# A change to a kernel

A Trainium2 kernel in Tile. Each change is traced through the code before it is run; then its result is given, and at the end why.

## The inputs

From the reference program:

~~~python
D_MODEL = 2048
BATCH = 1
SEQ = 512
DEPTH = 1
DEC_BATCH = 8
DEC_SEQ = 4
PAST_LEN = 1024
PAGE_SIZE = 128
HEAD_DIM = 128
N_HEADS = D_MODEL // HEAD_DIM
NSA_HEADS = N_HEADS // 2
FOX_HEADS = N_HEADS - NSA_HEADS
NSA_KV_HEADS = NSA_HEADS // 4
NSA_GROUP = NSA_HEADS // NSA_KV_HEADS
NSA_WIDTH = NSA_HEADS * HEAD_DIM
FOX_WIDTH = FOX_HEADS * HEAD_DIM
MIX_WIDTH = NSA_WIDTH + FOX_WIDTH
CMP_BLOCK = 32
SEL_BLOCK = 64
SEL_TOPK = 16
WINDOW = 512
Q_BLOCK = 128
FORCED_SCORE = 1e4
RMS_EPS = 1e-6
IN_SPLITS = (NSA_WIDTH, 6 * NSA_KV_HEADS * HEAD_DIM, 3 * NSA_HEADS, NSA_WIDTH,
             FOX_WIDTH, FOX_WIDTH, FOX_WIDTH, FOX_HEADS, FOX_WIDTH)
IN_COLS = sum(IN_SPLITS)
kernel_name = 'nsa_fox_parallel_heads_step'
_drawn_inputs = setup_inputs
def setup_inputs(seed: int = 0) -> dict:
    key = jax.random.key(seed)
    ks = jax.random.split(key, 16)
    f32 = jnp.float32
    n_pages = PAST_LEN // PAGE_SIZE
    n_used = DEC_BATCH * n_pages
    n_pool = (5 * n_used + 3) // 4
    w_buf = min(WINDOW, PAST_LEN)
    nrm = jax.random.normal
    x_prompt = nrm(ks[0], (BATCH, SEQ, D_MODEL), f32)
    x_sample = nrm(ks[1], (DEC_BATCH, DEC_SEQ, D_MODEL), f32)
    cache_nsa_kv = nrm(ks[2], (DEPTH, n_pool, PAGE_SIZE, 4, NSA_KV_HEADS, HEAD_DIM), f32)
    cache_fox_kv = nrm(ks[3], (DEPTH, n_pool, PAGE_SIZE, 2, FOX_HEADS, HEAD_DIM), f32)
    cache_fox_logf = jax.nn.log_sigmoid(2.0 + nrm(ks[4], (DEPTH, n_pool, PAGE_SIZE, FOX_HEADS), f32))
    state_nsa_win = nrm(ks[5], (DEPTH, DEC_BATCH, w_buf, 2, NSA_KV_HEADS, HEAD_DIM), f32)
    page_table = jax.random.permutation(ks[6], n_pool)[:n_used].reshape(DEC_BATCH, n_pages).astype(jnp.int32)
    norm_in = 1.0 + 0.01 * nrm(ks[7], (DEPTH, D_MODEL), f32)
    w_in = nrm(ks[8], (DEPTH, D_MODEL, IN_COLS), f32) * D_MODEL ** -0.5
    b_gate = 0.1 * nrm(ks[9], (DEPTH, 3 * NSA_HEADS), f32)
    b_forget = 2.0 + 0.1 * nrm(ks[10], (DEPTH, FOX_HEADS), f32)
    cmp_pe = 0.1 * nrm(ks[11], (DEPTH, 2, CMP_BLOCK, HEAD_DIM), f32)
    cmp_w = nrm(ks[12], (DEPTH, 2, CMP_BLOCK, HEAD_DIM, HEAD_DIM), f32) * (CMP_BLOCK * HEAD_DIM) ** -0.5
    w_out = nrm(ks[13], (DEPTH, MIX_WIDTH, D_MODEL), f32) * MIX_WIDTH ** -0.5
    norm_final = 1.0 + 0.01 * nrm(ks[14], (D_MODEL,), f32)
    return {'x_prompt': x_prompt, 'x_sample': x_sample, 'cache_nsa_kv': cache_nsa_kv,
            'cache_fox_kv': cache_fox_kv, 'cache_fox_logf': cache_fox_logf,
            'state_nsa_win': state_nsa_win, 'page_table': page_table,
            'norm_in': norm_in, 'w_in': w_in, 'b_gate': b_gate, 'b_forget': b_forget,
            'cmp_pe': cmp_pe, 'cmp_w': cmp_w, 'w_out': w_out, 'norm_final': norm_final}
def setup_inputs(seed=0):
    import zlib
    import numpy as np
    out = dict(_drawn_inputs(seed))
    spreads = {}
    factors = {'norm_in': 5.581, 'b_gate': 7.805, 'norm_final': 31.033, 'cmp_pe': 4.721}
    for name, (base, spread) in spreads.items():
        noise = np.random.default_rng([zlib.crc32(name.encode()), seed]).standard_normal(out[name].shape)
        drawn = base * np.exp(spread * noise) if base else spread * noise
        out[name] = __import__('jax').numpy.asarray(drawn.astype(out[name].dtype))
    for name, factor in factors.items():
        out[name] = (out[name] * factor).astype(out[name].dtype)
    return out
~~~

## The kernel

This version passes the check below. Parts that the changes do not touch are left out, as marked.

~~~python
from contextlib import ExitStack, contextmanager
import concourse.bass as bass
import concourse.tile as tile
from concourse import mybir
from concourse._compat import with_exitstack
F32 = mybir.dt.float32
F32R = mybir.dt.float32r
I32 = mybir.dt.int32
AF = mybir.ActivationFunctionType
OP = mybir.AluOpType
AX = mybir.AxisListType
P = 128
NEG = -1e30
SCALE = 128.0 ** -0.5
D = 2048
KT = 16
SEQ = 512
NB = 8
NT = 4
TOK = 544
# ... lines 21 to 31 left out
class Clock:
    HOP = 0.25
    def __init__(self):
        self.t = dict(pe=0.0, dve=0.0, act=0.0, pool=0.0, sp=0.0)
        self.bus = self.ring = 0.0
        self.slot, self.wr, self.rd, self.plane, self.parts = {}, {}, {}, {}, {}
        self.end = 0.0
        self.stall = {}
        self.who = ""
    def key(self, ap):
        n = ap.tensor.name
        return (n, ap.offset // self.plane[n]) if n in self.plane else self.slot.get(n)
    def keys(self, ap):
        k, part = self.key(ap), self.parts.get(ap.tensor.name)
# ... lines 46 to 51 left out
    def ready(self, ap):
        return max(max(self.wr.get(k, (0.0, 0))[0], self.rd.get(k, (0.0, 0))[0]) for k in self.keys(ap)) + self.HOP
    def cost(self, eng, op, out, ins, accum):
        if eng == "pe":
# ... lines 56 to 64 left out
        if eng == "act":
            return 0.19 + 0.00081 * n + (0.19 if accum else 0.0)
        if eng == "dve" and op == "transpose":
            return 0.15 + n * 0.00105
        if eng == "dve":
# ... lines 70 to 72 left out
    def note(self, eng, op, a, k):
        aps = [x for x in a if isinstance(x, bass.AP)] + [k[n] for n in ("in_", "bias", "scale") if isinstance(k.get(n), bass.AP)]
        outs = []
        if "out" in k:
            outs.append(k["out"])
        else:
            outs.append(aps.pop(0))
        accum = k.get("accum_out")
        if accum is not None:
            outs.append(accum)
        start = self.t[eng]
        reads = [s for x in aps for s in self.keys(x)]
        writes = [s for x in outs for s in self.keys(x)]
        for s in reads:
            w = self.wr.get(s)
            if w:
                start = max(start, w[0] + (self.HOP if w[1] != eng else 0.0))
        for s in writes:
            for d in (self.wr, self.rd):
                w = d.get(s)
                if w and not ("dma" in op and w[1] == "dma"):
# ... lines 94 to 99 stand in the diff
                self.t[eng] = start = start + (1.04 if "indirect" in op else 0.75)
            else:
                self.ring = start = max(start, self.ring) + 0.47
                self.t[eng] += 0.06
            size = 4.0 * max(x.shape[0] * elems(x) for x in outs)
            self.bus = max(self.bus, start + 0.65) + size / 320e3
            end = self.bus + 1.0
            eng = "dma"
        else:
# ... lines 109 to 114 stand in the diff
        for s in writes:
            if s:
                self.wr[s] = (end, eng)
class Engine:
    def __init__(self, clock, eng, name):
        self.clock, self.eng, self.name = clock, eng, name
    def __getattr__(self, op):
        fn = getattr(self.eng, op)
        def call(*a, **k):
            self.clock.note(self.name, op, a, k)
            return fn(*a, **k)
        return call
class Engines:
    def __init__(self, nc, clock):
        self.nc = nc
        for attr, name in (("tensor", "pe"), ("vector", "dve"), ("scalar", "act"), ("gpsimd", "pool"), ("sync", "sp")):
            setattr(self, attr, Engine(clock, getattr(nc, attr), name))
    def __getattr__(self, n):
        return getattr(self.nc, n)
class Tiles:
    def __init__(self, clock, pl, name):
        self.clock, self.pl, self.name, self.count = clock, pl, name, {}
    def tile(self, shape, dtype, name, tag=None, bufs=1):
        tag = tag or name
        t = self.pl.tile(shape, dtype, name=name, tag=tag, bufs=bufs)
        n = self.count.get(tag, 0)
        self.count[tag] = n + 1
        self.clock.slot[t.tensor.name] = (self.name, tag, n % bufs)
        return t
    def free_at(self, tag, bufs, ahead=0):
        k = (self.name, tag, (self.count.get(tag, 0) + ahead) % bufs)
        return max(self.clock.wr.get(k, (0.0, 0))[0], self.clock.rd.get(k, (0.0, 0))[0])
class Streams:
    AHEAD = 0.5
    def __init__(self, clock):
        self.clock = clock
        self.items = []
        self.flags = set()
        self.left = {"tr": 2, "nat": 2}
    def add(self, gen, front=False, filler=False):
# ... lines 155 to 157 left out
        else:
            self.items.append(s)
    def pump(self):
        c = self.clock
        moved = again = False
        while True:
            again = False
            for s in list(self.items):
# ... lines 166 to 172 left out
                c.end = now
                c.who = s["gen"].__name__
                try:
                    r = next(s["gen"])
                except StopIteration:
                    self.items.remove(s)
                    c.who = ""
                    continue
                c.who = ""
# ... lines 182 to 184 left out
                elif isinstance(r, tuple):
                    s["flags"] = r
                elif isinstance(r, list):
                    s["at"] = max(c.ready(x) for x in r)
                elif callable(r):
                    s["test"] = r
                elif not s["filler"]:
                    s["at"] = c.end
            if not again:
                return moved
    def take(self, n=1):
        yield lambda: self.left["tr"] >= n and all(self.psum.free_at("tr", 2, i) + 0.1 <= self.clock.t["pe"] for i in range(n))
# ... lines 197 to 204 left out
    def until(self, done):
        idle = 0
        while not done():
# ... lines 208 to 210 left out
            self.clock.t["pe"] += 0.1
            self.clock.stall["idle"] = self.clock.stall.get("idle", 0.0) + 0.1
# ... lines 213 to 222 left out
def trunk_step(ctx, tc, x_prompt, x_sample, cache_nsa_kv, cache_fox_kv, cache_fox_logf, state_nsa_win,
# ... lines 224 to 226 left out
    clock = Clock()
    nc = Engines(tc.nc, clock)
# ... lines 229 to 231 left out
    def tile_pool(name, **kw):
        with tc.tile_pool(name=name, bufs=1, **kw) as pl:
            yield Tiles(clock, pl, name)
# ... lines 235 to 240 left out
    S = Streams(clock)
    S.psum = psum
    flags = S.flags
    def scratch(name, shape):
        ap = nc.dram_tensor(name, shape, F32, kind="Internal").ap()
        clock.plane[ap.tensor.name] = elems(ap)
# ... lines 247 to 250 left out
    m_scr = scratch("scr_m", [16, P, TOK])
    z_scr = scratch("scr_z", [32, P, TOK])
# ... lines 253 to 260 left out
    def con_rows(*parts):
        rows = dict(t=[[0, 4], [0, 8], [1, 4]], h=[[0, 4], [1, 8], [0, 4]], b=[[1, 4], [0, 8], [0, 4]],
                    k=[[32, 4], [16, 2], [0, 4], [1, 4]], i8=[[1, 8]], i14=[[1, 14]], nb=[[1, 8], [0, 4]], nt=[[0, 8], [1, 4]],
                    n32=[[32, 32]], jj=[[1, SEQ]], rel=[[-P, 4], [32, 16]], sel=[[4, 4], [0, 8], [1, 4]])
        n = 0
        for part, names in zip(parts, (("t", "h", "b", "k"), ("i8", "i14", "nb", "nt", "n32", "rel", "sel"), ("jj",))):
            a = n
            for name in names:
# ... lines 269 to 271 left out
                iota(part[:, n - a:n - a + w], rows[name], dict(i14=1, rel=31).get(name, 0), 0)
# ... lines 273 to 282 left out
    def cp(out, in_, scale=1.0):
        nc.scalar.activation(out, in_, AF.Copy, scale=scale)
# ... lines 285 to 289 left out
    def split(*parts):
        for hi, lo, src, *sc in parts:
            cp(hi, src, *sc)
# ... lines 293 to 299 left out
    def mm(out, a, b, start=True, stop=True):
        nc.tensor.matmul(out, a, b, start=start, stop=stop, skip_group_check=True)
# ... lines 302 to 308 left out
    tri_le = cst.tile([P, P], F32, name="tri_le")
    nc.vector.tensor_scalar(tri_le, jp, 0.0, None, op0=OP.is_ge)
# ... lines 311 to 314 left out
    ones = cst.tile([P, P], F32, name="ones")
    nc.vector.memset(ones, 1.0)
    bias32 = cst.tile([P, 32], F32, name="bias32")
    w_0 = []
    h_hi = keep.tile([P, KT, TOK], F32R, name="h_hi")
    h_lo = keep.tile([P, KT, TOK], F32R, name="h_lo")
    def by_rows(t):
        clock.parts[t.tensor.name] = (KT * TOK, TOK)
        return t
    by_rows(h_hi), by_rows(h_lo)
# ... lines 325 to 327 left out
    lf_p = keep.tile([P, 4, 8], F32, name="lf_p")
# ... lines 329 to 331 left out
    rsb = keep.tile([P, TOK], F32, name="rsb")
    tiles = []
    raws, wsp, later = {}, {}, []
    W_RAW, W_AHEAD = 4, 2
    def w_dma(m):
# ... lines 337 to 339 left out
        spec = tiles[t]
        raws[m] = raw = wts.tile([P, 4, P], F32, name="raw", bufs=W_RAW)
        src = spec["w"]
        ld = src.shape[-1]
        c = spec.get("rows", (0, 1, 2, 3))[c]
        for (col, n, at) in spec["cols"]:
# ... lines 346 to 353 left out
    def w_split(m, part):
# ... lines 355 to 357 left out
        n = tiles[t]["m"]
        raw = raws[m][:, :, :n]
        if part == 0:
            wsp[m] = [wts.tile([P, 4, P], F32R, name=w, bufs=W_AHEAD + 1) for w in ("whi", "wlo")]
            cp(wsp[m][0][:, :, :n], raw)
        else:
            low(*(x[:, :, :n] for x in wsp[m]), raw)
            del raws[m]
            w_dma(m + W_RAW)
    def run_tiles(t0, t1):
        for t in range(t0, t1):
            spec = tiles[t]
            if t == 0:
                S.need("begun")
            if t - 2 >= 0:
                S.need(f"post{t - 2}")
            n = spec["m"]
            zt = stg.tile([P, TOK], F32, name="zt", bufs=2)
            cuts = spec.get("cuts", ((0, HALF), (HALF, TOK)))
            ps = [psum.tile([P, b - a], F32, name="pz", tag="pz", bufs=2) for a, b in cuts]
            if t >= n_in:
                spec["post"].ahead()
            for c in range(4):
                m = t * 4 + c
                if t == 0:
                    S.need(*[f"x{c * 4 + kk}" for kk in range(4)])
                    for hf, cut in enumerate(cuts):
                        sl = slice(*cut)
                        for b in (h_hi, h_lo):
                            for kk in range(4):
                                mm(ps[hf][kk * 32:kk * 32 + 32], w_0[0][:, m * 4 + kk], b[:, c * 4 + kk, sl].bitcast(F32),
                                   c == 0 and b is h_hi, c == 3 and b is h_lo)
                            S.pump()
                    w_split(m + W_AHEAD, 0)
                    w_split(m + W_AHEAD, 1)
                    if c == 3:
                        for hf, cut in enumerate(cuts):
                            cp(zt[:, slice(*cut)], ps[hf])
                        flags.add("t0")
                    S.pump()
                    continue
                hi, lo = wsp.pop(m)
                if "rows" in spec:
                    S.need(*[f"h{spec['rows'][c] * 4 + kk}" for kk in range(4)])
                for hf, cut in enumerate(cuts):
                    sl = slice(*cut)
                    for kk in range(4):
                        k = spec.get("rows", (0, 1, 2, 3))[c] * 4 + kk
                        mm3(ps[hf][:n], (hi[:, kk, :n], lo[:, kk, :n]), (h_hi[:, k, sl], h_lo[:, k, sl]),
                            c == 0 and kk == 0, c == 3 and kk == 3)
# ... lines 408 to 416 stand in the diff
            def post(t=t, spec=spec, zt=zt):
                yield [zt]
                if t == 1:
                    yield "rsb"
                    nc.vector.tensor_tensor(zt, zt, rsb, op=OP.mult)
                yield from spec["post"](zt)
                flags.add(f"post{t}")
            S.add(post(), front=True)
            S.pump()
    def store_natural(zt, dst_p, dst_s, keep_at=None):
        yield from S.take_nat()
        nat = stg.tile([P, TOK // 32, 32], F32, name="nat", bufs=2)
        yield [nat]
        nc.vector.transpose(nat.rearrange("p t f -> p (t f)"), zt)
        yield
        by_token = lambda ap, at, row, q: dram(ap, at + q * 32, [[row, 32], [32 * row, SEQ // 32], [1, 32]])
        for q in range(4):
            rows = nat[q * 32:q * 32 + 32]
            nc.sync.dma_start(by_token(*dst_p, q), rows[:, :SEQ // 32])
            if len(dst_s.ap) == 4:
                nc.sync.dma_start(dram(dst_s, q * 32, list(dst_s.ap)[1:]), rows[:, SEQ // 32])
            if keep_at is not None:
                nc.sync.dma_start(by_token(n_scr, keep_at * SEQ * P, P, q), rows[:, :SEQ // 32])
        if len(dst_s.ap) == 3:
            nc.sync.dma_start(dst_s, nat[:, SEQ // 32])
# ... lines 442 to 452 left out
    def post_qn(h):
        def f(zt):
            nc.sync.dma_start(z_scr[h], zt)
# ... lines 456 to 458 left out
    def post_nkv(slot, kvh):
        def f(zt):
            if slot in (2, 4):
                nc.sync.dma_start(z_scr[28 + (slot - 2) + kvh], zt)
            yield from store_natural(zt, *dst_nsa(slot, kvh), {0: 12 + kvh, 1: 14 + kvh, 3: 8 + kvh, 5: 10 + kvh}.get(slot))
            flags.add(f"nkv{slot}{kvh}")
        return f
    def post_qf(h):
        def f(zt):
            nc.sync.dma_start(z_scr[8 + h], zt)
            nc.vector.tensor_scalar(qs_f[:, h, :], zt[:, SEQ:TOK], SCALE, None, op0=OP.mult)
# ... lines 470 to 472 left out
    def post_kf(h):
        def f(zt):
            nc.sync.dma_start(z_scr[16 + h], zt)
            nc.vector.tensor_copy(ks_f[:, h, :], zt[:, SEQ:TOK])
            yield from store_natural(zt, *dst_fox(h, 0))
            flags.add(f"k{h}")
        return f
    def post_vf(h):
        def f(zt):
            yield from store_natural(zt, *dst_fox(h, 1), h)
            flags.add(f"v{h}")
        return f
    def post_gf(zt):
        yield from S.take()
        ps = tr_tile([P, 5, 32])
        for i in range(5):
            m = P if i < 4 else 32
            mm(ps[:m, i, :], zt[:, i * P:i * P + m], w_0[1])
        flags.add("post0")
        yield "rsb"
# ... lines 493 to 497 left out
        for i in range(5):
            m = P if i < 4 else 32
            nc.vector.scalar_tensor_tensor(z[:m, i, :], ps[:m, i, :], rs[:m, i:i + 1], bias32[:m], op0=OP.mult, op1=OP.add)
# ... lines 501 to 513 left out
        ef = e[:, :, 24:]
        u = t(gb, 120, 8)
        nc.vector.tensor_scalar(u, ef, 1.0, None, op0=OP.add)
        l = t(gb, 160, 8)
        nc.scalar.activation(l, u, AF.Ln)
        r = t(gb, 200, 8)
        nc.vector.tensor_scalar(r, u, 1.0, None, op0=OP.subtract)
        nc.vector.tensor_tensor(r, ef, r, op=OP.subtract)
        ru = t(gb, 240, 8)
        nc.vector.reciprocal(ru, u)
        nc.vector.tensor_tensor(r, r, ru, op=OP.mult)
        yield
        nc.vector.tensor_tensor(l, l, r, op=OP.add)
        nc.vector.tensor_scalar(a, zf, 0.0, None, op0=OP.min)
        nc.vector.tensor_tensor(lf_p, a[:, :4], l[:, :4], op=OP.subtract)
        nc.vector.tensor_tensor(lf_s, a[:32, 4], l[:32, 4], op=OP.subtract)
        yield
        nc.sync.dma_start(dram(fox_logf_prompt, 0, [[8, P], [8 * P, 4], [1, 8]]), lf_p)
# ... lines 532 to 540 stand in the diff
        yield from S.take()
        pt = tr_tile([8, 4, P])
        for i in range(4):
            nc.tensor.transpose(pt[:, i, :], dcum[:, i, :], ident)
        yield
        yield from S.take_nat()
        dt_ = stg.tile([P, TOK // 32, 32], F32, name="nat", bufs=2).rearrange("p t f -> p (t f)")[:8, :SEQ].rearrange("p (a b) -> p a b", a=4)
        nc.vector.tensor_copy(dt_, pt)
        S.put()
        yield
        nc.sync.dma_start(d_scr, dt_.rearrange("p a b -> p (a b)"))
        S.put_nat()
        flags.add("gf")
    def load(t, src):
        nc.sync.dma_start(t, src)
        return t
    def load_page(t, cache, i, rows):
        x = i // 8 % 2
# ... lines 559 to 571 left out
    def pair(pl, shape, name, bufs=1):
        return [pl.tile(shape, F32R, name=name + x, tag=name + x, bufs=bufs) for x in "hl"]
    def fox_prompt(pl, hh):
# ... lines 575 to 580 left out
        def apply():
            for h in heads:
# ... lines 583 to 587 left out
                for pr in range(2):
# ... lines 589 to 618 left out
                    cp(ot, acc)
# ... lines 620 to 623 left out
        for h in heads:
# ... lines 625 to 636 left out
            for pr in range(2):
# ... lines 638 to 640 left out
                for il in range(2):
# ... lines 642 to 646 left out
                    ps = tr_tile([P, SEQ])
                    mm3(ps[:, :nn], (q[0][:, i * P:n], q[1][:, i * P:n]), (k[0][:, :nn], k[1][:, :nn]), True, True)
                    p = pl.tile([P, 256 + 256 * pr], F32, name=f"fp{pr}", bufs=2)
                    pp.append(p)
# ... lines 651 to 653 left out
                    yield [ps, p]
                    nc.vector.tensor_tensor(p[:, i * P:n], p[:, i * P:n], cmask, op=OP.add)
                    st = pl.tile([P, 4], F32, name="fst", bufs=4)
                    ss.append(st)
                    nc.vector.tensor_tensor_reduce(p[:, :n], ps[:, :n], p[:, :n], 1.0, -3e38, OP.add, OP.max,
# ... lines 659 to 669 left out
                jobs.append(pp)
# ... lines 671 to 678 left out
    def fox_sample_setup():
        sm = fxk.tile([32, 6, 32], F32, name="sm")
        brow, same, incl, low, valid, fmask = (sm[:, i, :] for i in range(6))
# ... lines 682 to 690 left out
        nc.vector.tensor_scalar(same, brow, bcol, None, op0=OP.is_equal)
        nc.vector.tensor_tensor(incl, same, tri_le[:32, :32], op=OP.mult)
        nc.vector.tensor_tensor(low, same, tri_gt[:32, :32], op=OP.mult)
        nc.vector.tensor_scalar(valid, jp[:32, :32], 0.0, None, op0=OP.is_le)
        nc.vector.tensor_tensor(valid, valid, same, op=OP.mult)
        nc.vector.tensor_scalar(fmask, valid, 1e30, -1e30, op0=OP.mult, op1=OP.add)
        irep = fxk.tile([32, 4, 32], F32, name="irep")
        nc.vector.tensor_copy(irep, ident[:32, None, :32].to_broadcast([32, 4, 32]))
        FS.update(incl=incl, low=low, fmask=fmask, irep=irep.rearrange("p g a -> p (g a)"))
# ... lines 700 to 723 left out
        for x in range(4):
            rows = [t[:, x // 2, x % 2 * 4:x % 2 * 4 + 4].rearrange("p k a -> p (k a)") for t in (lg, cs)]
            mm(tq[:, x, :], rows[0], tri_gt, x == 0, False)
            mm(tq[:, x, :], rows[1], ones, False, x == 3)
        yield
        sf = fx.tile([P, 1040], F32, name="ft", bufs=2)[:, :512]
        cp(sf, tq.rearrange("p k j -> p (k j)"))
# ... lines 731 to 736 left out
    def fox_sample(hh):
        seq = [(0, bq, kq * 4 + k) for kq in range(2) for bq in range(2) for k in range(4)]
        seq += [(1, bq, kb) for bq in range(2) for kb in range(8)]
        pages, at = {}, [0, 0]
# ... lines 741 to 748 left out
                                  lambda c: c[0, :, 1, hs, :].rearrange("p h d -> p (h d)"))
                    else:
                        gather(pg[:, b], dram(cache_fox_kv, 0, [[512, n_pool * 512], [1, 512]]),
                               IX["f"][hh][:, bq * 8 + kb, b:b + 1])
                at[0] += 1
        qb = fx.tile([P, 4, 4, 64], F32, name="fqb")
        nc.vector.memset(qb, 0.0)
        yield ("fs_setup",)
        ahead()
        yield tuple(f"{n}{4 * hh + g}" for g in range(4) for n in "qk")
        s = fx.tile([P, 1056], F32, name="fss")
        load(s[:, :1024], dram(f_scr, hh * 32 * 1024, [[1024, 32], [0, 4], [1, 1024]]))
        for b in range(4):
            for db in range(4):
                nc.vector.tensor_copy(
                    qb[b * 32:b * 32 + 32, db].rearrange("p g (q c) -> p g q c", q=2)[:, :, :, b * 4:b * 4 + 4],
                    qs_f[db * 32:db * 32 + 32, hs].rearrange("p g (q c) -> p g q c", q=2)[:, :, :, b * 4:b * 4 + 4])
# ... lines 766 to 771 stand in the diff
        for g in range(4):
            q = slice(g * 32, g * 32 + 32)
            mm(tn[q, :32], qs_f[:, hh * 4 + g, :], ks_f[:, hh * 4 + g, :], False, False)
            mm(tn[q, :32], FS["incl"], lm[:, g, :], False, False)
            mm(tn[q, 32:33], FS["incl"], lf_s[:, hh * 4 + g:hh * 4 + g + 1], False, True)
        yield
        dcol = fx.tile([P, 1], F32, name="dcol", bufs=2)
        nc.vector.tensor_copy(s[:, 1024:], tn[:, :32])
        nc.vector.tensor_copy(dcol, tn[:, 32:33])
        S.put()
        def scores(acc, half, bq, kp, t):
            for c in range(2):
                db = half * 2 + c
                for g in range(4):
                    mm(acc[g * 32:g * 32 + 32, kp * 256:(kp + 1) * 256], qb[:, db, g, bq * 16:bq * 16 + 32],
                       t.rearrange("p k (a g c i) -> p g c k a i", a=4, g=4, c=2)[:, g, c], bq == 0 and db == 0, bq == 1 and db == 3)
        for kq in range(2):
            acc = psum.tile([P, SEQ], F32, name="accv", tag="accv", bufs=1)
# ... lines 790 to 804 left out
            sl = s[:, kq * 512:(kq + 1) * 512]
            nc.vector.scalar_tensor_tensor(sl, acc, dcol, sl, op0=OP.add, op1=OP.add)
# ... lines 807 to 819 left out
        for kq in range(2):
# ... lines 821 to 825 left out
            for k in range(4):
                o = (kq * 4 + k) * P
                (cp if k % 2 else nc.vector.tensor_copy)(turn(pt[:, o:o + P]), flat(tp[:, k, :]))
# ... lines 829 to 836 left out
        for bq in range(2):
# ... lines 838 to 841 left out
            for kb in range(8):
                pg = pages.pop(at[1])
                yield [pg, pt, acc]
                for b in range(4):
                    o = kb * P + (bq * 4 + b) * 16
                    mm(acc[b * 32:b * 32 + 32], pt[:, o:o + 32], pg[:, b], kb == 0, False)
# ... lines 848 to 850 left out
            for b in range(4):
                o = (bq * 4 + b) * 16
                mm(acc[b * 32:b * 32 + 32], pn[:, o:o + 32], vsn, False, True)
            yield
            cp(ob, acc)
# ... lines 856 to 867 left out
    def compress(pl):
# ... lines 869 to 891 left out
        for kv in range(2):
# ... lines 893 to 907 left out
            for v in range(2):
                sl = slice(v * 16, v * 16 + 16)
                yield from split((cb[0][:, :, sl], cb[1][:, :, sl], cq[:, :, sl]))
            ps, psc = s_tile([P, SEQ]), s_tile([34, P])
            def products(s, c, w, X):
                cc = s * 2 + c
                mm3(ps, (w[0][:, c, :], w[1][:, c, :]), (X[0][:, c, :], X[1][:, c, :]), cc == 0, cc == 31)
                mm3(psc, (cb[0][:, cc, :], cb[1][:, cc, :]), (w[0][:, c, :], w[1][:, c, :]), cc == 0, cc == 31)
            prev = None
            for s in range(17):
                if s < 16:
# ... lines 919 to 926 left out
                    for bh in range(2):
# ... lines 928 to 936 left out
                        parts.append((o[0], o[1], t.rearrange("p (a c i) -> p c a i", c=2, i=32)))
# ... lines 938 to 946 left out
            cp(pn, psc)
# ... lines 948 to 957 left out
            src = ps.rearrange("p (b v n) -> p v b n", b=8, v=2)
# ... lines 959 to 966 left out
            else:
# ... lines 968 to 977 left out
                cp(vn, tp)
                vq = pl.tile([16, 2, P], F32, name="vq")
                cp(vq, tq)
# ... lines 981 to 985 left out
    def nsa_prompt(pl):
# ... lines 987 to 999 left out
        def apply():
            for kvh in range(2):
# ... lines 1002 to 1010 left out
                for _ in range(8):
# ... lines 1012 to 1017 left out
                    for j in range(nj + 2):
# ... lines 1019 to 1029 left out
                        elif j == nj:
# ... lines 1031 to 1051 left out
                    cp(ot, acc.rearrange("p (g t) -> p g t", g=2))
# ... lines 1053 to 1057 left out
        for kvh in range(2):
# ... lines 1059 to 1064 left out
            for br in range(2):
                t = load(pl.tile([P, SEQ], F32, name="nz", bufs=2), z_scr[(28 if br == 0 else 30) + kvh][:, :SEQ])
                yield [t]
                sl = slice(br * P, (br + 1) * P)
                yield from split((K[0][:, :, sl], K[1][:, :, sl], t.rearrange("p (j k) -> p j k", k=P)))
            kb = kc[:, None, kvh * 16:kvh * 16 + 16].to_broadcast([P, 4, 16])
            yield from split((K[0][:, :, 256:272], K[1][:, :, 256:272], kb))
            for pr in range(2):
# ... lines 1073 to 1076 left out
                for g in range(2):
# ... lines 1078 to 1080 left out
                    bias.append(b)
# ... lines 1082 to 1084 left out
                    q.append(qq)
                yield
                for i in range(4):
# ... lines 1088 to 1101 left out
                    for g in range(2):
                        lhs = tuple(q[g][x][:, i * P:n] for x in range(2))
                        st = pl.tile([P, 8], F32, name="nst", bufs=4)
                        ss.append(st)
                        for c, (ja, jb) in enumerate(chunks):
                            ps = s_tile([P, SEQ])
                            yield [ps]
                            w = (jb - ja) * 256
                            end = c == len(chunks) - 1
                            if end and w == 256:
                                mm3(ps[:, :272], lhs, tuple(K[x][:, ja, :272] for x in range(2)), True, True)
                                sc_ = ps[:, 256:272]
                            else:
                                mm3(ps[:, :w], lhs, tuple(K[x][:, ja:jb, :256] for x in range(2)), True, True)
                            if end and w == 512:
# ... lines 1117 to 1120 left out
                            sv = ps[:, :w].rearrange("p (j r k) -> p r j k", r=2, k=P)
# ... lines 1122 to 1127 left out
                            if end:
# ... lines 1129 to 1139 left out
                    nc.vector.tensor_tensor(pc, pc, sc[:, 0:2, None].to_broadcast([P, 2, 16]), op=OP.subtract)
# ... lines 1141 to 1147 left out
                    nc.vector.tensor_tensor(pc, pc, sc[:, 2:4, None].to_broadcast([P, 2, 16]), op=OP.mult)
                    scale(1)
                    jobs.append((h0, i, pg, pc))
        yield "nsap"
    def nsa_sample(pl):
# ... lines 1153 to 1155 left out
        qz = load(T("qz", [P, 8, 32]), dram(z_scr, SEQ, [[TOK, P], [P * TOK, 8], [1, 32]]))
        ks = load(T("ks", [P, 4, 32]), dram(z_scr, 28 * P * TOK + SEQ, [[TOK, P], [P * TOK, 4], [1, 32]]))
# ... lines 1158 to 1169 left out
        def page_in():
            if pages:
# ... lines 1172 to 1174 left out
                got.append(t)
        def win_in():
            if wins:
                part, b, half = wins.pop()
                wgot.append(load(T("wk", [P, 2, 256], SWK), dram(
# ... lines 1180 to 1184 left out
        sel_v = con_load(T("sel_v", [32, P]), "sel")
# ... lines 1186 to 1214 left out
            nc.vector.tensor_scalar(sf[:, 1, :], r[:2, 0, :], -1.0, -1024.0 + 512 * x, op0=OP.mult, op1=OP.add)
            nc.vector.tensor_scalar(sf[:, 1, :], sf[:, 1, :], ab[:, 1:2], ab[:, 0:1], op0=OP.mult, op1=OP.add)
            nc.vector.tensor_tensor(srow[:, x, :], sf[:, 1, :], sf[:, 0, :], op=OP.mult)
        yield
        qv = T("qv", [P, 2, 4, 32])
        nc.scalar.activation(qv, jp[:, :1, None, None].to_broadcast([P, 2, 4, 32]), AF.Copy, scale=0.0)
        for _ in range(SWK - 1):
            win_in()
        yield
        for grp in range(2):
            kc = load(T("kvc", [P, 2, 256]), kc_scr)
            eqb = T("eqb", [P, 1], 2)
            nc.vector.tensor_scalar(eqb, bcol, float(4 * grp), None, op0=OP.add)
            for v in range(2):
                nc.vector.tensor_scalar(qv[:, v, :, v * 16:v * 16 + 16].rearrange("p b (g t) -> p b g t", t=4),
                                        qz[:, v * 4:v * 4 + 4, grp * 16:grp * 16 + 16].rearrange("p g (b t) -> p b g t", t=4),
                                        SCALE, None, op0=OP.mult)
# ... lines 1232 to 1237 stand in the diff
            gm, relc, rb = T("gm", [P, 3, 8]), T("relc", [P, 256]), T("rb", [P, 40])
            nc.vector.tensor_scalar(rb[:, :8], i8, eqb, NEG, op0=OP.not_equal, op1=OP.mult)
            nc.vector.tensor_scalar(rb[:, 8:], n32, float(31 - 1024), tcol, op0=OP.add, op1=OP.subtract)
            nc.vector.tensor_tensor(relc.rearrange("p (b n) -> p b n", b=8), rb[:, :8, None].to_broadcast([P, 8, 32]),
                                    rb[:, None, 8:].to_broadcast([P, 8, 32]), op=OP.add)
            reln, okn, ok2 = T("reln", [P, 32]), T("okn", [P, 32]), T("ok2", [P, 32])
            nc.vector.tensor_scalar(reln, nnb[:, 1, :], tcol, None, op0=OP.subtract)
            nc.vector.tensor_scalar(okn, nnb[:, 0, :], eqb, None, op0=OP.is_equal)
            nc.vector.scalar_tensor_tensor(ok2, reln, 0.0, okn, op0=OP.is_le, op1=OP.mult)
            nc.vector.tensor_tensor(reln, reln, ok2, op=OP.mult)
            nc.vector.tensor_scalar(ok2, ok2, 1e30, -1e30, op0=OP.mult, op1=OP.add)
            nc.vector.tensor_tensor(reln, reln, ok2, op=OP.add)
            yield
            nc.vector.tensor_tensor(gm, tg.rearrange("p (h r) -> p r h", r=3), hm[:, None, :].to_broadcast([P, 3, 8]), op=OP.mult)
            S.put()
            gr = T("gr", [P, 3], 2)
            nc.vector.tensor_reduce(gr, gm, axis=AX.X, op=OP.add)
            PT = T("PT", [P, 14, P])
            ps = s_tile([P, 256])
            yield [kc]
            for v in range(2):
                mm(ps, qall[v], kc[:, v, :], v == 0, v == 1)
            yield
            st, pcs = T("sst", [P, 16], 2), T("t2", [P, 256])
            nc.vector.scalar_tensor_tensor(pcs, relc, slope, ps, op0=OP.mult, op1=OP.add)
# ... lines 1263 to 1275 left out
            mm(tsc, G, scr)
# ... lines 1277 to 1288 left out
            for br in range(2):
                nk = 1024 if br == 0 else 512
                ps = [s_tile([P, SEQ]) for _ in range(nk // SEQ)]
                prev = None
                def scores_of(half, kt):
                    dst = ps[half // 2]
                    for v in range(2):
                        for bb in range(4):
                            mm(dst[bb * 32:bb * 32 + 32, (half % 2) * 256:(half % 2) * 256 + 256], qv[:, v, bb, :], kt[:, bb, v, :],
                               v == 0 and half % 2 == 0, False)
                    if half % 2:
                        mm(dst, srow[:, 1 if br else half // 2, :], jrow, False, True)
                yield list(ps)
                for half in range(nk // 256):
                    kt = pl.tile([P, 4, 2, 256], F32, name="skt", bufs=2)
                    for bb in range(4):
# ... lines 1305 to 1318 left out
                        (cp if bb % 2 else nc.vector.tensor_copy)(kt[:, bb], tp.rearrange("p v k d -> p v (k d)"))
# ... lines 1320 to 1326 left out
                for v in range(2):
                    mm(tn, qall[v], ks[:, br * 2 + v, :], v == 0, v == 1)
# ... lines 1329 to 1336 left out
                if br == 0:
                    for x in range(2):
                        nc.vector.tensor_tensor_reduce(p[:, x * SEQ:(x + 1) * SEQ].rearrange("p (k c) -> p k c", c=64),
                                                       ps[x].rearrange("p (k c) -> p k c", c=64),
                                                       mb[:, x * 8:x * 8 + 8, None].to_broadcast([P, 8, 64]), 1.0,
                                                       st[:, 5 + 3 * x:6 + 3 * x], OP.add, OP.max,
                                                       accum_out=st[:, 8 - 4 * x:9 - 4 * x])
                else:
                    nc.vector.tensor_tensor(p[:, :4], ps[0][:, :4], wmask, op=OP.add)
                    nc.vector.tensor_copy(p[:, 4:nk], ps[0][:, 4:nk])
# ... lines 1347 to 1359 left out
                for b0 in range(0, nk // P, 4):
# ... lines 1361 to 1365 left out
                    (cp if b0 == 0 else nc.vector.tensor_copy)(PT[:, 8 * br + b0:8 * br + b0 + 4], tp)
# ... lines 1367 to 1376 left out
            def values(k, srcs, n=P, first=False, last=False):
                for bb in range(4):
                    mm(acc[bb * 32:bb * 32 + 32], PT[:n, k, bb * 32:bb * 32 + 32], srcs[bb], first, last)
# ... lines 1380 to 1397 left out
            cp(orw, acc)
# ... lines 1399 to 1404 left out
            for v in range(2):
                nc.vector.tensor_copy(o_s[:, v * 4:v * 4 + 4, grp * 16:grp * 16 + 16].rearrange("p g (b t) -> p b g t", t=4),
                                      tp[:, v, :].rearrange("p (b h t) -> p b h t", b=4, h=8)[:, :, v * 4:v * 4 + 4, :])
            S.put()
        flags.add("nsas")
    MX = {}
    def post_z(hd):
        def f(zt):
            if "mx" in MX:
                nc.scalar.activation(MX["mx"][:, hd, :], zt, AF.Silu)
                MX["kept"].add(hd)
            else:
                nc.scalar.activation(zt, zt, AF.Silu)
                yield
                nc.sync.dma_start(m_scr[hd], zt)
            flags.add(f"z{hd}")
            yield
        return f
    def mix(hd):
        yield (f"z{hd}", "mx", f"nsap{hd}" if hd < 8 else f"foxp{hd - 8}")
        m = MX["mx"][:, hd, :]
        if hd not in MX["kept"]:
            load(m, m_scr[hd])
        oz = load(MX["pl"].tile([P, SEQ], F32, name="oz", bufs=4), o_scr[hd])
        yield [oz, m]
        nc.vector.tensor_tensor(m[:, :SEQ], m[:, :SEQ], oz, op=OP.mult)
        yield "nsas" if hd < 8 else f"foxs{(hd - 8) // 4}"
        nc.vector.tensor_tensor(m[:, SEQ:], m[:, SEQ:], o_s[:, hd, :], op=OP.mult)
        flags.add(f"mix{hd}")
    def turn_in(hd):
        yield (f"mix{hd}", "in_done")
        m = MX["mx"][:, hd, :]
        cp(h_hi[:, hd, :], m)
        low(h_hi[:, hd, :], h_lo[:, hd, :], m)
        flags.add(f"h{hd}")
    def post_y(n, r0=0, r1=4, smp=True):
        nr = r1 - r0
        got = []
        def ahead():
            if fin and not got:
                got.append(load(fin.tile([P, 4, P], F32, name="xr", bufs=2)[:, :nr],
                                dram(x_prompt, r0 * P * D + n * P, [[D, P], [D * P, nr], [1, P]])))
                if smp:
                    got.append(load(fin.tile([32, P], F32, name="xs", bufs=2), dram(x_sample, n * P, [[D, 32], [1, P]])))
        def f(zt):
            yield "fin"
            ahead()
            xr, xs = got[0], got[-1]
            sl = slice(n * P, (n + 1) * P)
            yield from S.take(2)
            psn = tr_tile([P, 4, P])[:, :nr]
            for i in range(nr):
                nc.tensor.transpose(psn[:, i, :], zt[:, (r0 + i) * P:(r0 + i + 1) * P], ident)
            if smp:
                pss = tr_tile([32, P])
                nc.tensor.transpose(pss, zt[:, SEQ:TOK], ident)
            yield
            nc.vector.tensor_tensor(res[:, r0:r1, sl], psn, xr, op=OP.add)
            if smp:
                nc.vector.tensor_tensor(res[:32, 4, sl], pss, xs, op=OP.add)
            S.put(2)
            yield
            for i in [*range(r0, r1)] + [4] * smp:
                m = P if i < 4 else 32
                jk = fin.tile([P, P], F32, name="fjk", bufs=2)
                nc.scalar.activation(jk[:m], res[:m, i, sl], AF.Square, accum_out=ssq[:m, i, n:n + 1])
            yield
            nc.vector.tensor_tensor(res[:, r0:r1, sl], res[:, r0:r1, sl], nfb[:, None, sl].to_broadcast([P, nr, P]), op=OP.mult)
            if smp:
                nc.vector.tensor_tensor(res[:32, 4, sl], res[:32, 4, sl], nfb[:32, sl], op=OP.mult)
        f.ahead = ahead
        return f
    def finish(r0, r1, smp, last):
        yield tuple(f"post{t}" for t in range(n_in, last + 1))
# ... lines 1479 to 1484 left out
        for i in range(a, b):
            m = P if i < 4 else 32
            for q in range(2):
                sl = slice(q * 1024, (q + 1) * 1024)
                if q == 0:
                    nc.vector.tensor_scalar(res[:m, i, sl], res[:m, i, sl], rso[:m, i - a:i - a + 1], None, op0=OP.mult)
                else:
                    nc.scalar.activation(res[:m, i, sl], res[:m, i, sl], AF.Copy, scale=rso[:m, i - a:i - a + 1])
                for x in range(2 * q, 2 * q + 2):
                    later.append((y_prompt if i < 4 else y_sample, (i * P * D if i < 4 else 0) + x * 512, m, i, x))
# ... lines 1495 to 1499 left out
        dst, at, m, i, x = later.pop(0)
# ... lines 1501 to 1510 left out
    def add_tile(w, cols, post):
        tiles.append({"w": w, "cols": cols, "m": sum(c[1] for c in cols), "post": post})
    def add_in(col, post):
        add_tile(w_in2, [(col, P, 0)], post)
# ... lines 1515 to 1523 left out
    n_in = len(tiles)
    for n in range(KT - N_TWO):
        add_tile(w_out2, [(n * P, P, 0)], post_y(n))
    for rows, cut in (((2, 4, True), (256, TOK)), ((0, 2, False), (0, 256))):
# ... lines 1528 to 1531 left out
    for t in range(n_in, len(tiles)):
        tiles[t]["rows"] = (0, 1, 2, 3)
    def start():
        with tile_pool("pre") as pre:
# ... lines 1536 to 1538 left out
            clock.parts[xt.tensor.name] = (4 * D, D)
# ... lines 1540 to 1547 left out
            clock.parts[ss.tensor.name] = (5, 1)
# ... lines 1549 to 1561 left out
            nc.vector.tensor_tensor(hs, ts, gT[:, :, None].to_broadcast([P, KT, 32]), op=OP.mult)
            cp(h_hi[:, :, SEQ:], hs)
# ... lines 1564 to 1575 left out
                nc.vector.scalar_tensor_tensor(h_lo[:, k, :SEQ], tp, g, h_hi[:, k, :SEQ], op0=OP.mult, op1=OP.subtract)
                flags.add(f"x{k}")
                if k == 3:
                    flags.add("begun")
            yield "t0"
            for i in range(4):
                if i != 1:
                    nc.scalar.activation(jk("a"), xt[:, :, i, :], AF.Square, accum_out=ss[:, i:i + 1])
                else:
                    nc.vector.tensor_tensor_reduce(jk("d"), xt[:, :, i, :], xt[:, :, i, :], 1.0, 0.0, OP.mult, OP.add,
                                                   accum_out=ss[:, i:i + 1])
            yield [ss]
            rstd_of(ss, 5, rs, tmp)
            yield
            dg = pre.tile([P, 5, P], F32, name="dg")
            for i in range(5):
                m = P if i < 4 else 32
# ... lines 1593 to 1600 stand in the diff
            flags.add("rsb")
        flags.add("started")
    IX = {}
    def index_tiles():
        ptb = big().bitcast(I32)[:, :64]
        pid = fsk.tile([64, 1], I32, name="pid")
        nc.gpsimd.dma_start(ptb, dram(page_table, 0, [[0, P], [1, 64]]))
        nc.gpsimd.dma_start(pid, dram(page_table, 0, [[1, 64], [1, 1]]))
        w_0.append(fx.tile([P, 1040], F32, name="ft", bufs=2)[:, :512].rearrange("p (k n) -> p k n", n=32))
        for (col, n, at) in tiles[0]["cols"]:
            nc.gpsimd.dma_start(w_0[0][:, :, at:at + n], dram(w_in[0], col, [[w_in.shape[-1], P], [P * w_in.shape[-1], KT], [1, n]]))
        jr, sm, jk = (big() for _ in range(3))
        pat = [jr[:, i * P:(i + 1) * P] for i in range(4)]
        for t, p in zip(pat, ([[1, 4], [0, 8], [32, 4]], [[0, 4], [1, 8], [0, 4]], [[0, 4], [4, 32]], [[1, 4], [0, 32]])):
            iota(t, p, 0, 0)
        i8, steps, rows4 = sm[:, :8], sm[:, 8:16], sm[:, 16:20]
        iota(i8, [[1, 8]], 0, 0)
        iota(steps, [[16, 8]], 0, 0)
        iota(rows4, [[4 * 32, 4]], 0, 0)
        at, ptf, sel = sm[:, 64:128].rearrange("p (a b) -> p a b", a=8), sm[:, 128:192], sm[:, 192:256]
# ... lines 1621 to 1627 left out
        w_0.append(fx.tile([P, 32], F32, name="id4", tag="lm"))
# ... lines 1629 to 1634 left out
        nc.vector.tensor_tensor(at, ptk, isk[:, None, :].to_broadcast([P, 8, 8]), op=OP.mult)
        ptc = fsk.tile([P, 8], F32, name="ptc")
        nc.vector.tensor_reduce(ptc, at, axis=AX.X, op=OP.add)
        for q in range(2):
            nc.vector.tensor_tensor(sel[:, q * 32:q * 32 + 32].rearrange("p (k b) -> p k b", b=4),
                                    ptf[:, q * 32:q * 32 + 32].rearrange("p (b k) -> p k b", b=4),
                                    isb[:, None, :].to_broadcast([P, 8, 4]), op=OP.mult)
        rows = sel.rearrange("p (k b) -> p k b", b=4)
# ... lines 1643 to 1645 left out
        for hh in range(2):
# ... lines 1647 to 1649 left out
            nc.vector.tensor_tensor(rows, rows4[:, None, :].to_broadcast([P, 16, 4]), pf[:, :, None].to_broadcast([P, 16, 4]), op=OP.add)
# ... lines 1651 to 1654 left out
        for kv in range(2):
            cidx[kv] = fsk.tile([P, 8, 8], I32, name=f"ci{kv}")
            nc.vector.tensor_scalar(cb_, cb_, 4.0 if kv == 0 else 1.0, float(kv), op0=OP.mult, op1=OP.add)
            nc.vector.tensor_tensor(at, steps[:, None, :].to_broadcast([P, 8, 8]), cb_[:, :, None].to_broadcast([P, 8, 8]), op=OP.add)
# ... lines 1659 to 1667 left out
    def last_stage():
        nonlocal fin, res, ssq, nfb
        yield ("fox", "mx")
        fin = pool("fin")
        res = fin.tile([P, 5, D], F32, name="res")
        clock.parts[res.tensor.name] = (5 * D, D // 2)
# ... lines 1674 to 1676 left out
        flags.add("fin")
    fin = res = ssq = nfb = None
    side = dict(side="right")
    if True:
        fsk = pool("fsk")
        fxk = ctx.enter_context(tile_pool("fxk", **side))
        fxs = ExitStack()
        fx = fxs.enter_context(tile_pool("fx", **side))
        qs_f = fxk.tile([P, 8, 32], F32, name="qs_f")
        ks_f = fxk.tile([P, 8, 32], F32, name="ks_f")
        ptrow = fsk.tile([1, 64], I32, name="ptrow")
        def nsa():
            yield ("idx", "started")
            with tile_pool("phc") as pl:
                yield from compress(pl)
            with tile_pool("phn") as pl:
                yield from nsa_prompt(pl)
            with tile_pool("phs") as pl:
                yield from nsa_sample(pl)
            pl = ctx.enter_context(tile_pool("mxp"))
            MX.update(mx=by_rows(pl.tile([P, 16, TOK], F32, name="mx")), pl=pl, kept=set())
            flags.add("mx")
        def fox():
            nonlocal fx
            for hh in range(2):
                if hh:
                    fx = fxs.enter_context(tile_pool("fx", **side))
                yield from fox_sample(hh)
                fxs.close()
                with tile_pool("phf", **side) as pl:
                    yield from fox_prompt(pl, hh)
            flags.add("fox")
        S.add(start(), front=True)
        S.add(index_tiles(), front=True)
        S.add(fox_sample_setup())
        S.add(fox())
        S.add(nsa())
        for hd in range(16):
            S.add(mix(hd))
            S.add(turn_in(hd))
        S.add(last_stage())
        run_tiles(0, n_in)
        flags.add("in_done")
        S.need("mx")
    run_tiles(n_in, len(tiles))
# ... lines 1722 to 1726 left out
def kernel(**inputs):
# ... lines 1728 to 1732 left out
    for name in _INS:
        a = _np.ascontiguousarray(inputs[name])
        arrays[f"in_{name}"] = a
        args.append(nc.dram_tensor(f"in_{name}", a.shape, mybir.dt.from_np(a.dtype), kind="ExternalInput").ap())
    for i, shape in enumerate(_OUTS):
        args.append(nc.dram_tensor(f"out_{i}", shape, F32, kind="ExternalOutput").ap())
# ... lines 1739 to 1742 left out
~~~

## The check

Each version is built for the chip and then run in the instruction-level simulator with its race detector on. The run must end, and the outputs must be finite and agree with the reference within bounds. A version can fail by a data race, a semaphore race, a deadlock, NaN or inf, wrong values, a read of memory that it has not written, or a refusal by the build. The simulator fills memory that was never written with NaN and refuses most reads of bytes that still belong to an earlier tile. Tile gives a tile its slot at its first write; tiles of one tag take their slots in the order in which the code first writes them, while other ready work may be reordered; a deadlock over slots is found when the kernel is built.

## Change 1, to the kernel above

~~~diff
--- before.py
+++ after.py
@@ -94,6 +94,15 @@
                     start = max(start, w[0] + (self.HOP if w[1] != eng else 0.0))
         dma = "dma" in op
         if eng == "pe" and start > self.t[eng] + 0.02:
+            best=None
+            for s in reads:
+                w = self.wr.get(s)
+                if w and w[0] + (self.HOP if w[1] != eng else 0.0) >= start-1e-6: best=('R',w[1],s)
+            for s in writes:
+                for d in (self.wr, self.rd):
+                    w = d.get(s)
+                    if w and w[0] + (self.HOP if w[1] != eng else 0.0) >= start-1e-6: best=('W',w[1],s)
+            self.__dict__.setdefault('log',[]).append((start,start-self.t[eng],self.who,op,best))
             self.stall[self.who] = self.stall.get(self.who, 0.0) + start - self.t[eng]
         if dma:
             if eng == "pool":
@@ -109,6 +118,7 @@
             end = start + self.cost(eng, op, outs[0], aps, accum is not None)
             self.t[eng] = end
             self.end = max(self.end, end + self.HOP)
+            b=self.__dict__.setdefault('busy',{}).setdefault(eng,[]); b.append((start,end-start)); self.__dict__.setdefault('ops',[]).append((start,end,eng,op,self.who,outs[0].tensor.name))
         for s in reads:
             if s:
                 self.rd[s] = max(self.rd.get(s, (0.0, 0)), (end, eng))
@@ -408,9 +418,14 @@
                         if kk == 3 and c == 3:
                             if 1 < t < n_in:
                                 S.need("rsb")
+                            late = max(clock.t["dve"], clock.t["pe"]) > max(clock.t["act"], clock.t["pe"]) + 0.2
+                            if not 1 < t < n_in:
+                                (cp if late else nc.vector.tensor_copy)(zt[:n, sl], ps[hf][:n])
+                            elif late:
+                                cp(zt[:n, sl], ps[hf][:n])
+                                nc.gpsimd.tensor_tensor(zt[:n, sl], zt[:n, sl], rsb[:n, sl], op=OP.mult)
+                            else:
                                 nc.vector.tensor_tensor(zt[:n, sl], ps[hf][:n], rsb[:n, sl], op=OP.mult)
-                            else:
-                                cp(zt[:n, sl], ps[hf][:n])
                         if hf == len(cuts) - 1 and kk % 2 == 0:
                             w_split(m + W_AHEAD, kk // 2)
                         S.pump()
@@ -532,9 +547,9 @@
         nc.sync.dma_start(dram(fox_logf_sample, 0, [[8, 32], [1, 8]]), lf_s)
         yield from S.take()
         pd = tr_tile([P, 4, 8])
-        for i in range(4):
-            for j in range(i + 1):
-                mm(pd[:, i, :], tri_le if j == i else ones, lf_p[:, j, :], j == 0, j == i)
+        mm(pd, tri_le, lf_p, True, False)
+        for j in range(3):
+            mm(pd[:, j + 1:], ones, lf_p[:, j, None, :].to_broadcast([P, 3 - j, 8]), False, j == 2)
         yield
         nc.vector.tensor_copy(dcum, pd)
         S.put()
@@ -766,6 +781,7 @@
         lm = fx.tile([32, 4, 32], F32, name="lm")
         nc.vector.tensor_tensor(lm, FS["low"][:, None, :].to_broadcast([32, 4, 32]),
                                 lf_s[:, hs, None].to_broadcast([32, 4, 32]), op=OP.mult)
+        yield [lm]
         yield from S.take()
         tn = tr_tile([P, 40])
         mm(tn[:, :32], FS["irep"], FS["fmask"], True, False)
@@ -1232,6 +1248,7 @@
             qall = [qv[:, v].rearrange("p b r -> p (b r)") for v in range(2)]
             sel = T("sel", [32, P])
             nc.vector.tensor_scalar(sel, sel_v, float(-16 * grp), None, op0=OP.is_equal)
+            yield [sel]
             yield from S.take()
             tg = tr_tile([P, 24])
             mm(tg, sel, gat_s)
@@ -1593,8 +1610,7 @@
                 nc.vector.tensor_scalar(dg[:m, i, :m], ident[:m, :m], rs[:m, i:i + 1], None, op0=OP.mult)
             yield [dg]
             pa, pb = (psum.tile([P, w], F32, name="pre", tag=tag, bufs=1) for w, tag in ((SEQ, "accv"), (32, "acc")))
-            for i in range(4):
-                mm(pa[:, i * P:(i + 1) * P], ones, dg[:, i, :])
+            mm(pa, ones, dg[:, :4].rearrange("p i t -> p (i t)"))
             mm(pb, ones[:32], dg[:32, 4, :32])
             nc.vector.tensor_copy(rsb[:, :SEQ], pa)
             nc.vector.tensor_copy(rsb[:, SEQ:], pb)
~~~

### Trace

1. The diff, hunk by hunk.
- `Clock.note`, first hunk: Python bookkeeping (`best`, `log`) over `reads` and `writes`.
- `Clock.note`, second hunk: Python lists `busy` and `ops`.
- `run_tiles`: the evacuation of `ps[hf]` (tag "pz", bufs 2) into `zt` (bufs 2) picks its engine by `late`; a new GpSimd `tensor_tensor` touches `zt` and `rsb`.
- `post_gf`: ten matmuls into `pd` [128, 4, 8] become four; the moving operand is `lf_p`, whole or broadcast.
- `fox_sample`: `yield [lm]` before `S.take()`.
- `nsa_sample`: `yield [sel]` before `S.take()`.
- `start`: four matmuls into `pa` [128, 512] (tag "accv") become one, reading `dg[:, :4]`.

2. Clock hunks. Can they raise at build time? `reads`, `writes`, `start` and `outs` are all set above the new lines, and `self.who` is set in `__init__`. `outs[0].tensor.name` is the attribute `key` reads. No timing value changes and no instruction is emitted.

3. Evacuation branches, by tile.
- t = 0 leaves at `continue` and never reaches the hunk.
- t = 1: plain copy on ScalarE or VectorE; `post` then waits on "rsb" and applies `tensor_tensor(zt, zt, rsb)`. The factor is applied once.
- Middle tile, 1 < t < n_in, not late: the old VectorE product.
- Same tile, late: `cp` writes `zt[:n, sl]`, then GpSimd multiplies in place by `rsb[:n, sl]`. The product is the same.
- t ≥ n_in up to the last: plain copy, no factor, as before.
`S.need("rsb")` still stands ahead of both branches that read `rsb`, and `flags.add("rsb")` follows the two copies that fill columns 0..511 and 512..543.

4. Are the new operands legal? The Trainium skill, PSUM — Partial Sum Buffer, states that GpSimd cannot touch PSUM, that VectorE may read it, and that a VectorE instruction takes at most one PSUM tensor input. The GpSimd instruction names `zt` and `rsb` only, from the `stg` and `keep` pools; the PSUM read is done by `cp`. The new `tensor_copy` has the single PSUM input `ps[hf][:n]`. All operands are F32 and start at partition 0, so each Q7 core reads the partitions it writes. The call passes `op=OP.mult` as the VectorE form does; `Clock.cost` for engine "pool" lies in lines left out.

5. Ordering of the evacuation. The chain is matmul, `cp`, GpSimd, then the reads of `zt` in `post`. All are traced accesses to pool tiles, and Tile writes the semaphores for them. With cuts (0, HALF) and (HALF, 544), `ps[0]` and `ps[1]` are two live tiles in separate banks, so a copy out of `ps[0]` does not share a bank with matmuls into `ps[1]`. If `late` differs between the halves, ScalarE (on a middle tile with GpSimd after it) and VectorE write disjoint columns of `zt` in SBUF, and ScalarE and VectorE each read their own bank.

6. Neighbours on GpSimd. That queue also issues the indirect gathers and the loads of `index_tiles`. Can a gather that waits for a slot block the product, or the reverse? The product waits on `cp` and `rsb`, both traced earlier, and takes no slot, since `cp` makes the first write of `zt`. A cycle closed by a gather's slot wait needs a slot that is freed by an access traced after the gather; the product adds none. The `ahead` logic that paces pages is left out.

7. `pd`, values. The old loop gave pd[i] = tri_le·lf[i] + Σ_{j<i} ones·lf[j]. The new first matmul gives pd[i] = tri_le·lf[i] for i = 0..3, over columns 0..31.
- j = 0: `pd[:, 1:]`, columns 8..31, shape [128, 3, 8], adds ones·lf[0] to i = 1, 2, 3.
- j = 1: columns 16..31 add lf[1] to i = 2, 3.
- j = 2: columns 24..31, shape [128, 1, 8], add lf[2] to i = 3.
So pd[0] has no extra term, pd[1] has lf0, pd[2] has lf0 + lf1, pd[3] has lf0 + lf1 + lf2. This equals the old sum, in another fp32 order.

8. `pd`, written-bits. The same page states that a first matmul clears the bits over the bank on the quadrants written and sets them on its own columns, and that later ones add where the bit is set. `mm(pd, tri_le, lf_p, True, False)` has 128 output partitions and sets columns 0..31. The three later matmuls carry `start=False` and fall inside those columns, so all add. The tile holds 128 bytes per partition, inside one bank, and no other group opens in it before `tensor_copy(dcum, pd)`. Only the last matmul has the stop flag, covering columns 24..31; the page says that flag has no effect on the bits, and `mm` passes `skip_group_check=True`.

9. `pd`, operands. `lf_p` [128, 4, 8] is fully written by `tensor_tensor(lf_p, a[:, :4], l[:, :4])` earlier in `post_gf`. The broadcast gives steps [row, 128], [0, 3 − j], [1, 8]; the partition comes from dim 0, and the elements read are 8j..8j+7, at most 23 of 32. Output and moving shapes agree on every trip. Is a zero step legal on the moving operand of a matmul? The Trainium skill does not say, and no printed matmul uses one. This question stays open as a possible refusal.

10. `pa`. Is all of `dg[:, :4]` written? The loop writes `dg[:m, i, :m]` with m = 128 for i = 0..3, which is 4 × 128 columns on 128 partitions; the partly written plane i = 4 is outside the slice. The rearrange merges steps 128 and 1 into a run of 512. The Trainium skill, TensorE: Matmul & The Clock Gate, gives 128×512 as the largest moving operand for all dtypes; 512 fp32 is 2048 bytes, exactly one bank. Column i·128 + t receives Σ_p dg[p, i, t] = rs[t, i], as in the old loop. Start and stop default to True, so it overwrites. The removed matmuls carried no explicit waits.

11. The two yields. A list sets `s["at"]` through `c.ready`, and `lm` and `sel` come from `Tiles.tile`, so each has a slot key. Neither stream holds a "tr" token at that point, because `S.take()` comes after the yield. The delay is a clock value and ends as `until` advances the clock. `lm` shares tag "lm" with `id4` (`w_0[1]`), but its write is traced before the yield, where it was. `sel` is written before the yield and read by `mm(tg, sel, gat_s)` after it.

12. Shifted interleaving. The new costs change the order in which streams are traced. Could a tile be reused before its reader is traced? `S.need(f"post{t - 2}")` guards the two `zt` slots, and both "pz" tiles are evacuated inside their own tile's loop. The token counts in `left` guard "tr" and "nat". The bodies of `need`, `put`, `tr_tile` and `s_tile` are left out. `pa` and `pb` are written and read with no yield between.

13. Weighing. No fault follows from the printed lines: values match in steps 3, 7 and 10, and no new read meets unwritten bytes. Two risks remain possible: a refusal of the zero-step moving operand, then a slot deadlock from the changed trace order. The riskiest new access is the accumulation into `pd[:, j + 1:]`, opened by `mm(pd, tri_le, lf_p, True, False)`. The forecast is a pass.

Verdict before the run: it passes the check (chance of passing: 77 in 100).

### Result

The version deadlocked.

~~~text
DeadlockException: Deadlock detected!
Tile oz_14607 (needed by I-14608, InstDMACopy from kernel.py::135) is waiting for a slot of tag 'oz' (without tag= or offset=, a tile's tag is its name) of pool 'mxp' (bufs=4); all of that tag's slots are held by oz_14595, oz_14598, oz_14601, oz_14604.
If the tiles on a line above must be live at the same time, raise bufs= for their tag or give some of them another tag.
  line 1755, in kernel: with tile.TileContext(nc) as tc:
~~~

## Trying a fix

The message says that DMA I-14608 needs a fifth `oz` while oz_14595, 14598, 14601 and 14604 hold all 4 slots of pool 'mxp'. Each `mix` stream writes its `oz` with a load, then leaves at `yield [oz, m]`; the only reader stands behind that yield. The names lie 3 apart, room for one `oz` load and one `m_scr` load per head, so likely five heads were traced back to back, with no product between them. The changed evacuation lines and yields likely moved "mx" behind five z tiles, so its flag woke them together. A repair must put one held tile's reader ahead of the fifth load. "tr" and "nat" are counted in `left`; `oz` is not. A count of 4 there fits any burst, up to 16 heads, and needs no more SBUF.

~~~diff
--- before.py
+++ after.py
@@ -161,5 +161,5 @@
         self.items = []
         self.flags = set()
-        self.left = {"tr": 2, "nat": 2}
+        self.left = {"tr": 2, "nat": 2, "oz": 4}
     def add(self, gen, front=False, filler=False):
         s = dict(gen=gen, flags=(), at=0.0, test=None, filler=filler)
@@ -1440,4 +1440,6 @@
     def mix(hd):
         yield (f"z{hd}", "mx", f"nsap{hd}" if hd < 8 else f"foxp{hd - 8}")
+        yield lambda: S.left["oz"] > 0
+        S.left["oz"] -= 1
         m = MX["mx"][:, hd, :]
         if hd not in MX["kept"]:
@@ -1446,4 +1448,5 @@
         yield [oz, m]
         nc.vector.tensor_tensor(m[:, :SEQ], m[:, :SEQ], oz, op=OP.mult)
+        S.left["oz"] += 1
         yield "nsas" if hd < 8 else f"foxs{(hd - 8) // 4}"
         nc.vector.tensor_tensor(m[:, SEQ:], m[:, SEQ:], o_s[:, hd, :], op=OP.mult)
~~~

A fifth load is traced only after the product of one of the four held tiles, so every slot wait points back to work already traced. The token is returned before the wait for "nsas" or "foxs", and its holder waits only for `[oz, m]`, so the count cannot lock the streams. The left-out `pump` likely tests a callable just before it resumes the stream, as `take` needs. The remaining risk is a second slot or value fault hidden by this one. Chance of passing: 76 in 100.

The patched version passed the check.

The run confirms that a count of four live `oz` tiles closes the deadlock, with every line of the change kept; the patched version was not run on a chip. The patch cures the fault for the check and gives up only loads traced beyond four ahead. That the flag "mx" fell behind five z tiles, and that `pump` tests a callable just before it resumes a stream, were guesses at left-out lines. Which changed line moved the order was not tested. Putting a reader ahead of the fifth load is not the only possible repair, as the try had it: the message also offers a larger `bufs=` for the tag, which was not tried.

## Why change 1 failed

The rule comes from the check's text and the message: tiles of one tag take their slots at their first writes, in code order, and tiles that must be live at once need that many slots. Sixteen `mix` streams run side by side, with `yield [oz, m]` between each first write and its reader. Before the change likely only the clock-driven trace order kept them within the slots. The message does not print the edge that holds the four readers behind the fifth load; likely it runs through queue order.

On a chip. The build stops while the instructions are being ordered, so no program exists and nothing reaches a chip.

The trace in hindsight. Step 12 raised the right question, "Could a tile be reused before its reader is traced?", and gave reasons for `zt`, "pz", "tr", "nat", `pa` and `pb` only. It took those tags as the whole set and never visited `mix`. The printed code showed the gap: `for hd in range(16):` with `S.add(mix(hd))`, a tag with `bufs=4`, `yield [oz, m]` between load and reader, and no token like `S.take()`. All `mix` streams also wait on the single flag "mx", so many can be released together. Step 13 then ranked a slot deadlock second, without naming a tag, and forecast a pass.

The first risk, the zero-step moving operand of step 9, did not materialise: the patched version keeps that matmul and passes the check. The counts in steps 7, 8 and 10 hold.

To carry over. When a change alters the modelled costs or yields that decide the trace order of cooperating streams, list every tag whose first write and last reader are separated by a yield, and compare the number of streams that can stand between the two with `bufs`. Where that number can exceed `bufs` and no token count or flag guard limits it, the tag is protected by timing alone.
